# A change to a kernel

A Trainium2 kernel in raw Bass. Each change is traced through the code before it is run; then its result is given, and at the end why.

## The inputs

From the reference program:

~~~python
D_MODEL = 1024
BATCH = 1
SEQ = 128
DEPTH = 2
DEC_BATCH = 1
DEC_SEQ = 512
PAST_LEN = 128
GRID_W = 64
HEAD_DIM = 64
N_DIR = 2
ATT_WIDTH = 3 * D_MODEL // 8
ATT_HEADS = ATT_WIDTH // HEAD_DIM
ATT_KV_HEADS = 2
ATT_GROUP = ATT_HEADS // ATT_KV_HEADS
KV_WIDTH = ATT_KV_HEADS * HEAD_DIM
WINDOW = 128
ATT_BLOCK = 128
ATT_SCALE = HEAD_DIM ** -0.5
ROPE_BASE = 10000.0
SSD_WIDTH = 3 * D_MODEL // 8
SSD_HEADS = SSD_WIDTH // HEAD_DIM
SSD_STATE = 64
SSD_GROUPS = 2
SSD_CONV = 5
SSD_CHUNK = 128
SSD_CONV_CH = SSD_WIDTH + 2 * SSD_GROUPS * SSD_STATE
RWKV_WIDTH = D_MODEL // 4
RWKV_HEADS = RWKV_WIDTH // HEAD_DIM
RWKV_W_RANK = 64
RWKV_A_RANK = 64
RWKV_G_RANK = 128
RWKV_COLS = 3 * RWKV_WIDTH + RWKV_W_RANK + RWKV_A_RANK + RWKV_G_RANK
RWKV_GN_EPS = 64e-5
RWKV_SPLITS = (RWKV_WIDTH, 2 * RWKV_WIDTH, 3 * RWKV_WIDTH, 3 * RWKV_WIDTH + RWKV_W_RANK, 3 * RWKV_WIDTH + RWKV_W_RANK + RWKV_A_RANK)
IN_COLS = sum(IN_SIZES)
DEEPNORM_ALPHA = (2 * DEPTH) ** 0.25
~~~

The reference program's inputs, by name, type and shape:

~~~text
x_prompt: float32 [1, 128, 1024]
x_sample: float32 [1, 512, 1024]
cache_k: float32 [1, 2, 128, 2, 64]
cache_v: float32 [1, 2, 128, 2, 64]
state_ssd: float32 [1, 2, 2, 6, 64, 64]
state_rwkv: float32 [1, 2, 2, 4, 64, 64]
c: float32 [1, 1024]
c_ctx: float32 [1024]
w_mod: float32 [2, 1024, 6144]
b_mod: float32 [2, 6144]
w_in: float32 [2, 1024, 2700]
w_out: float32 [2, 1024, 1024]
attn_sink: float32 [2, 6]
ssd_conv_w: float32 [2, 5, 640]
ssd_conv_b: float32 [2, 640]
ssd_dt_bias: float32 [2, 2, 6]
ssd_a_log: float32 [2, 2, 6]
ssd_d: float32 [2, 6]
ssd_norm_w: float32 [2, 384]
rwkv_mu: float32 [2, 1024]
rwkv_w0: float32 [2, 2, 256]
rwkv_w_up: float32 [2, 2, 64, 256]
rwkv_a0: float32 [2, 2, 256]
rwkv_a_up: float32 [2, 2, 64, 256]
rwkv_g_up: float32 [2, 128, 256]
rwkv_k_k: float32 [2, 256]
rwkv_k_a: float32 [2, 256]
rwkv_r_k: float32 [2, 4, 64]
rwkv_gn_w: float32 [2, 256]
rwkv_gn_b: float32 [2, 256]
ln1_w: float32 [2, 1024]
ln1_b: float32 [2, 1024]
ln2_w: float32 [2, 1024]
ln2_b: float32 [2, 1024]
ffn_w_in: float32 [2, 1024, 5632]
ffn_w_out: float32 [2, 2816, 1024]
~~~

## The kernel

This version passes the check below. Parts that the changes do not touch are left out, as marked.

~~~python
from contextlib import ExitStack
import numpy as np
import concourse.bass as bass
import concourse.mybir as mybir
ALU = mybir.AluOpType
ACT = mybir.ActivationFunctionType
F32 = mybir.dt.float32
F32R = mybir.dt.float32r
AX = mybir.AxisListType
P = 128
D = 1024
KT = D // P
DEPTH = 2
CTX = 128
# ... lines 15 to 20 stand in the diff
ATT_H = 6
ATT_T = 3
SSD_H = 6
# ... lines 24 to 26 left out
ALPHA = (2 * DEPTH) ** 0.25
# ... lines 28 to 32 left out
TQ, TK_, TV, TZ, TX, TB, TC, TR, TKK, TVV, TWA, TG = 0, 3, 4, 5, 8, 11, 12, 13, 15, 17, 19, 20
N_IN = 21
PW = TOK + 6
CTX0, LAT0 = 2, CTX + 4
# ... lines 37 to 47 stand in the diff
                     ("w0", 4), ("a0", 4), ("kk", 2), ("ka", 2), ("rk", 2), ("gnw", 2), ("gnb", 2),
                     ("ln1w", 8), ("ln1b", 8), ("ln2w", 8), ("ln2b", 8)):
    VEC[_name] = _n
# ... lines 51 to 56 left out
                     ("bprev", P), ("bnext", P), ("cos", LAT), ("sin", LAT), ("reset", TOK), ("eps", 4)):
    CON[_name] = _n
    _n += _cols
# ... lines 60 to 92 stand in the diff
    for name, size in sizes:
        out[name] = at
        at += size
    assert at <= SCR_SIZE, at
    return out
SA_ = place(("vt", 640), ("e", 2048), ("et", 2048), ("osb", 384), ("rot", 1024), ("nm", 30), ("mx", 30),
            ("sum", 30), ("es", 30), ("den", 30), ("nms", 30))
# ... lines 100 to 111 left out
    def sig(self, ins, sem):
        ins.then_inc(sem, 1)
        self.count[id(sem)] = self.count.get(id(sem), 0) + 1
        self.last = (sem, self.count[id(sem)])
    def own(self, ins):
        self.sig(ins, self.own_sem)
    def hold(self):
        self.eng.wait_ge(*self.last)
def build(nc, stream, xin, consts, conds, bmods, vecs, rows, kctx, vctx, lora, gup, ssd0, rwkv0,
          y_out, k_out, v_out, ssd_out, rwkv_out):
    ctx = ExitStack()
    with ctx:
# ... lines 124 to 143 left out
        bm = sb("bm", [P, DEPTH, MOD_T])
        row = sb("row", [P, NROW + ATT_H])
        kc = sb("kc", [P, CTX])
# ... lines 147 to 149 left out
        mod = sb("mod", [P, MOD_T, 2])
        cond = sb("cond", [P, KT, 2])
# ... lines 152 to 159 left out
        ps = ctx.enter_context(nc.psum_tensor("ps", [P, 8, 512], F32))
        psf = ps[:].rearrange("p b n -> p (b n)")
        pflat = proj[:].rearrange("p t n -> p (t n)")
        def C(name, n=P, j=0):
            a = CON[name] + j * n
            return con[:, a:a + n]
# ... lines 166 to 171 stand in the diff
        def S(where, name, n, a=0):
            a = where[name] + a
# ... lines 174 to 199 left out
        s_modps = sem("s_modps")
        s_mod = sem("s_mod")
# ... lines 202 to 222 left out
        a_ot = sem("a_ot")
        a_out = sem("a_out")
# ... lines 225 to 248 left out
        c_yf = sem("c_yf")
# ... lines 250 to 302 left out
        order = stream_order()
        NS = len(order)
# ... lines 305 to 311 left out
        def done(n):
            l, i = divmod(n, N_DENSE)
            return D_DOWN * l + i + 1
        def freed(n):
            l, i = divmod(n, N_DENSE)
# ... lines 317 to 321 left out
        def wait_pair_free(eng, n):
            l, i = divmod(n, N_DENSE)
# ... lines 324 to 345 left out
        OTOK = pflat[:, TR * PW:TR * PW + 1280].rearrange("p (c n) -> p c n", c=NCH)
# ... lines 347 to 361 left out
        for n, (kind, l, i) in enumerate(order):
            if kind == "mod":
                mods += 1
                used_by.append((s_modps, mods))
            else:
                dense_slots += 1
                used_by.append((s_wlow, dense_slots))
                split_slots.append((n, kind, l, i))
        PER_DENSE = IN_SLOTS + OUT_SLOTS + UP_SLOTS + DOWN_PAIRS * DOWN_PARTS
        def slot_read(q):
            n, kind, l, i = split_slots[q]
            if kind == "down":
                mp, part = divmod(i, DOWN_PARTS)
                return s_hid_used, (DOWN_PAIRS * l + mp) * FFN_T + min(KT * part + KT, FFN_T)
            first = {"in": D_IN, "out": D_OUT, "up": D_UP}[kind]
            return s_dense, D_DOWN * l + first + 2 * i + 2
        split_after = {KT - 3: 1, 2 * KT - 3: 2, FFN_T - 1: 3}
        def mod_to_h(e):
            g, k = divmod(e, KT)
# ... lines 381 to 383 left out
        def _(sp):
            sp.dma_start(con[:], consts).then_inc(s_const, 16)
            sp.dma_start(cond[:], conds).then_inc(s_const, 16)
            sp.dma_start(bm[:], bmods).then_inc(s_const, 16)
            for n in range(NS):
                if n == MOD_FIRST // 2:
# ... lines 390 to 394 left out
            for k in range(KT):
                sp.wait_ge(s_ln, 8 * (2 * DEPTH - 1) + k + 1)
                sp.dma_start(y_out[:, k], xt[:, k]).then_inc(s_y, 16)
            sp.wait_ge(s_y, 16 * KT)
            sp.wait_ge(s_out, 64 * DEPTH)
        @block.tensor
        def _(pe):
            tr = Track(pe, s_pe)
            mm = nc.tensor.matmul
# ... lines 404 to 407 left out
            def take(l, i):
                n = order.index(("mod", l, i))
                pe.wait_ge(s_slot[n % RING], 16 * (n // RING + 1))
# ... lines 411 to 427 stand in the diff
                dense_slot[0] += 1
                pe.wait_ge(s_wlow, q + 1)
                return q % 2
            def terms(out, a_hi, a_lo, b_hi, b_lo, first, last):
                mm(out, a_hi, b_hi, start=first, stop=False)
                mm(out, a_lo, b_hi, start=False, stop=False)
                return mm(out, a_hi, b_lo, start=False, stop=last)
            def dense(n, w, col, first=None):
                wait_pair_free(pe, n)
                acc = pair(n % 2)
# ... lines 438 to 463 stand in the diff
            def attention(l):
                for c in range(NCH):
                    ins = tp(psf[:, P * c:P * c + P], ch(TV, c))
                tr.sig(ins, a_v)
                for t in range(4):
                    if t >= 2:
                        pe.wait_ge(a_rope, 4 * l + t - 1)
                    tr.sig(mm(bank(2 + t % 2), C("perm"), proj[:, TQ + t, CTX:TOK], start=True, stop=True),
# ... lines 472 to 477 left out
                def scores(u):
                    qb, t = divmod(u, ATT_T)
# ... lines 480 to 485 left out
                    for hh in range(2):
# ... lines 487 to 490 left out
                        ins = mm(ps[:, b, 0:CTX], q, own, start=True, stop=True)
                        if blocks:
                            a = CTX + P * blocks[0]
                            ins = mm(ps[:, b, P:P + P * len(blocks)], q,
                                     proj[r, TK_, a:a + P * len(blocks)], start=True, stop=True)
                    tr.sig(ins, a_score)
                def turn(u):
                    qb, t = divmod(u, ATT_T)
# ... lines 499 to 501 left out
                    for hh in range(2):
                        for j in range(1 + len(keys(qb))):
                            ins = tp(ps[:, 4 + hh, P * j:P * j + P],
                                     S(SA_, "e", P, 1024 * (u % 2) + 512 * hh + P * j))
                    tr.sig(ins, a_tr)
                def values(u):
                    qb, t = divmod(u, ATT_T)
# ... lines 509 to 512 left out
                    for hh in range(2):
                        for j in range(1 + len(blocks)):
# ... lines 515 to 518 left out
                            ins = mm(bank(6, HD, P * t + HD * hh),
                                     S(SA_, "et", P, 1024 * (u % 2) + 512 * hh + P * j), v,
                                     start=(j == 0), stop=(j == len(blocks)))
                    tr.sig(ins, a_pv)
                def out(qb):
                    pe.wait_ge(a_on, 5 * l + qb + 1)
                    if qb:
                        pe.wait_ge(a_out, 5 * l + qb)
                    for t in range(ATT_T):
                        ins = tp(bank(7, P, P * t), S(SA_, "osb", P, P * t))
                    tr.sig(ins, a_ot)
                scores(0)
# ... lines 531 to 540 stand in the diff
                sm = SS_["small"]
                af, ab = scr[:, sm:sm + 30], scr[:, sm + 30:sm + 60]
                mm(bank(4, 30, 0), C("incf"), af, start=True, stop=True)
                mm(bank(4, 30, 30), C("incb"), ab, start=True, stop=True)
                mm(bank(4, 30, 60), C("strb"), af, start=True, stop=True)
                mm(bank(4, 30, 90), C("strf"), ab, start=True, stop=True)
                ins = mm(bank(4, 60, 120), C("ones"), scr[:, sm:sm + 60], start=True, stop=True)
                tr.sig(ins, c_cum)
                for c in range(NCH):
# ... lines 550 to 553 left out
                    for i, t in enumerate((TX, TX + 1, TX + 2, TB)):
                        ins = tp(bank(c % 2, P, P * i), ch(t, c))
                    tr.sig(ins, c_tr)
# ... lines 557 to 563 stand in the diff
                    for g in range(2):
# ... lines 565 to 570 stand in the diff
                        pe.wait_ge(c_ea, 5 * l + c)
                    for g in range(2):
                        mm(bank(2 + g, 384), C("strb"), S(SS_, "cs", 384, 384 * g), start=True, stop=False)
                        ins = mm(bank(2 + g, 384), C("strf"), S(SS_, "cs", 384, 768 + 384 * g),
# ... lines 575 to 579 left out
                    if c:
                        pe.wait_ge(c_ytok, 5 * l + c)
                        for g in range(2):
                            r = slice(HD * g, HD * g + HD)
                            for d in range(2):
# ... lines 585 to 590 stand in the diff
                        for d in range(2):
# ... lines 592 to 597 stand in the diff
                    for t in range(3):
                        ins = tp(bank(7, P, P * t), S(SS_, "y", P, P * t))
# ... lines 600 to 606 stand in the diff
                pe.wait_ge(c_xb, 5 * l + c + 1)
                pe.wait_ge(c_xe, 5 * l + c + 1)
                if c >= 2:
                    pe.wait_ge(c_cs, 5 * l + c - 1)
                for g in range(2):
                    for d in range(2):
                        ins = mm(ps[HD * g:HD * g + HD, 2 + c % 2, 192 * d:192 * d + 192],
                                 S(SS_, "xb", HD, 512 * c + 384 + HD * g),
                                 S(SS_, "xd", 192, 384 * d + 192 * g), start=True, stop=True)
                tr.sig(ins, c_st)
            def rwkv_features(l):
                pe.wait_ge(r_act, 2 * l + 2)
# ... lines 619 to 631 stand in the diff
                    for w in range(2):
# ... lines 633 to 645 stand in the diff
                for c in range(NCH):
                    for hp in range(2):
                        ins = tp(psf[:, 256 * c + P * hp:256 * c + P * hp + P], ch(TVV + hp, c))
                tr.sig(ins, r_v)
                for i in range(NCH):
                    cs = (0, 0) if i == 0 else (i, NCH - i)
                    for d in range(2):
# ... lines 653 to 660 left out
                        for w in range(2):
                            for hp in range(2):
                                for par in range(2):
                                    r = slice(HD * par, HD * par + HD)
                                    ins = mm(bank(2 * w + par, 256, 256 * hp),
# ... lines 666 to 668 left out
                    for d in range(2):
                        n = 10 * l + 2 * i + d
                        pe.wait_ge(r_mt0, n + 1)
                        for q in range(4):
                            ins = tp(bank(5 + 2 * d, P, P * q), S(SR_, "mt", P, 512 * d + P * q))
                        tr.sig(ins, r_m0ps)
                    for j in range(1, 7):
                        for d in range(2):
# ... lines 677 to 683 left out
                            for q in range(4):
                                ins = mm(bank(4 + 2 * d, P, P * q), lv_(d)[:, P * q:P * q + P],
                                         S(SR_, "m", P, 512 * d + P * q), start=True, stop=True)
                            tr.sig(ins, r_xps)
                        for d in range(2):
                            n = 10 * l + 2 * i + d
                            pe.wait_ge(r_xsb, x_count(l, i, d, j))
                            if j < 6:
                                for q in range(4):
                                    ins = mm(bank(5 + 2 * d, P, P * q), S(SR_, "mt", P, 512 * d + P * q),
                                             S(SR_, "x", P, 512 * d + P * q), start=True, stop=True)
                                tr.sig(ins, r_mps)
                            for q in range(4):
                                ins = mm(bank(4 + 2 * d, P, P * q), S(SR_, "x", P, 512 * d + P * q),
                                         S(SR_, "mt", P, 512 * d + P * q), start=True, stop=True)
                            tr.sig(ins, r_mps)
                    for d in range(2):
                        pe.wait_ge(r_gsb, 4 * (5 * l + i + 1))
                        for w in range(2):
                            for hp in range(2):
                                ins = tp(bank(d, P, 256 * w + P * hp),
# ... lines 705 to 708 left out
                    for par in range(2):
                        r = slice(HD * par, HD * par + HD)
                        for d in range(2):
                            for hp in range(2):
                                o = bank(2 + par, HD, HD * (2 * d + hp))
                                if i:
                                    mm(o, op_blocks(1, d, hp)[r, cs[d], 0:P],
                                       s0(d, hp)[r], start=True, stop=False)
                                ins = mm(o, S(SR_, "gk", P, 1024 * d + 512 * par + 256 * hp),
# ... lines 718 to 723 left out
                    for par in range(2):
                        for d in range(2):
                            for hp in range(2):
                                k = 4 * par + 2 * d + hp
                                ins = mm(bank(0, HD, HD * k),
# ... lines 729 to 732 left out
                    for par in range(2):
                        for d in range(2):
                            for hp in range(2):
# ... lines 736 to 738 left out
                                mm(o, S(SR_, "tok", HD, a + 256),
                                   VTOK[:, cs[d], HD * (2 * hp + par):HD * (2 * hp + par) + HD],
                                   start=True, stop=False)
                                ins = mm(o, S(SR_, "tok", HD, a), xs(1, HD, HD * k), start=False, stop=True)
                    tr.sig(ins, r_sps)
                    for par in range(2):
                        r = slice(HD * par, HD * par + HD)
                        for d in range(2):
                            for hp in range(2):
# ... lines 748 to 750 left out
                                if i:
                                    mm(o, op_blocks(1, d, hp)[r, cs[d], P:2 * P], s0(d, hp)[r],
                                       start=True, stop=False)
                                mm(o, S(SR_, "gk", P, a),
                                   VTOK[:, cs[d], HD * (2 * hp + par):HD * (2 * hp + par) + HD],
                                   start=(i == 0), stop=False)
                                ins = mm(o, S(SR_, "gb", P, a), xs(1, HD, HD * k), start=False, stop=True)
                    tr.sig(ins, r_ops2)
# ... lines 759 to 769 stand in the diff
                        t = 2 * i + j
                        if t < N_IN:
                            dense(base + t, w, P * j, first=(3 * l * KT if t == 0 else None))
                        else:
                            wait_pair_free(pe, base + t)
                            for c in range(NCH):
                                for k in range(KT):
                                    ins = terms(psf[:, 1024 + 12 * c:1024 + 12 * c + 12],
                                                xh[:, k, P * c:P * c + P], xl[:, k, P * c:P * c + P],
# ... lines 779 to 787 stand in the diff
                ssd(l)
                bar()
# ... lines 790 to 793 left out
                for i in range(OUT_SLOTS):
                    w = take_split()
                    for j in range(2):
                        dense(base + D_OUT + 2 * i + j, w, P * j,
                              first=((3 * l + 1) * KT if i == 0 and j == 0 else None))
                norm(2 * l, base + D_UP - 1)
                for i in range(UP_SLOTS):
                    w = take_split()
# ... lines 802 to 809 stand in the diff
                        wait_pair_free(pe, base + D_DOWN + 2 * i + j)
                    for k in range(FFN_T):
                        if k % KT == 0:
                            w = take_split()
                        e = (DOWN_PAIRS * l + i) * FFN_T + k
# ... lines 815 to 821 stand in the diff
                        tr.sig(ins, s_hid_used)
                norm(2 * l + 1, base + D_DOWN + 5)
                bar()
        @block.scalar
        def _(act):
# ... lines 827 to 841 left out
            def evict(n, out):
                act.wait_ge(s_dense, done(n))
                acc = pair(n % 2)
# ... lines 845 to 847 left out
                if padded(i):
                    tr.own(nc.scalar.copy(proj[:, i, CTX0:CTX0 + CTX], acc[:, 0:CTX]))
                    ins = nc.scalar.copy(proj[:, i, LAT0:LAT0 + LAT], acc[:, CTX:TOK])
# ... lines 851 to 853 left out
            def modulate(k, which, e):
# ... lines 855 to 857 left out
                for c, (a, b) in ((1, (CTX, TOK)), (0, (0, CTX))):
                    ins = A(rawh[:, k % 2, a:b], xt[:, k, a:b], ACT.Identity, bias=mod[:, sh + k, c:c + 1],
                            scale=mod[:, sc + k, c:c + 1])
# ... lines 861 to 865 left out
            def gated(n, k, gate, group, pr=None):
# ... lines 867 to 874 left out
                acc = pair(pr)
                tr.own(A(t2[:, k % 2, CTX:TOK], acc[:, CTX:TOK], ACT.Copy, scale=mod[:, gate + k, 1:2]))
                tr.sig(A(t2[:, k % 2, 0:CTX], acc[:, 0:CTX], ACT.Copy, scale=mod[:, gate + k, 0:1]),
                       s_free[n % 2])
            def norm(group, modulate_next):
# ... lines 880 to 885 left out
                tr.sig(A(rstd[:], pair(3), ACT.Sqrt, bias=C("eps", 1)), s_std)
# ... lines 887 to 891 left out
            tr.sig(A(cond[:], cond[:], ACT.Silu), s_cond)
            act.wait_ge(s_x, 16)
            act.wait_ge(s_mod, 1)
# ... lines 895 to 898 left out
            def attention(l):
                act.wait_ge(a_v, l + 1)
                tr.sig(nc.scalar.copy(S(SA_, "vt", 640), psf[:, 0:640]), a_vt)
                def nk(u):
                    qb = u // 3
                    if qb == 0:
                        return CTX
                    n = qb - 1
                    return P * (2 + min(n + 1, 3) - max(n - 1, 0))
                def exps(u):
                    qb, t = divmod(u, ATT_T)
# ... lines 910 to 912 left out
                    for hh in range(2):
                        k = 6 * qb + 2 * t + hh
                        ins = A(S(SA_, "e", nk(u), 1024 * (u % 2) + 512 * hh), ps[:, 2 * (u % 2) + hh, 0:nk(u)],
                                ACT.Exp, bias=S(SA_, "nm", 1, k), scale=SCALE, accum_out=S(SA_, "sum", 1, k))
# ... lines 917 to 920 left out
                for u in range(15):
                    qb, t = divmod(u, ATT_T)
# ... lines 923 to 936 left out
            def out(l, qb):
                act.wait_ge(a_ot, 5 * l + qb + 1)
                tr.sig(nc.scalar.copy(mix[:, 0:ATT_T, P * qb:P * qb + P],
                                      bank(7, 384).rearrange("p (t n) -> p t n", t=3)), a_out)
            def ssd(l):
                for t in range(5):
                    act.wait_ge(c_conv, 5 * l + t + 1)
                    cv = S(SS_, "ea", 646, 646 * (t % 2))
                    tr.own(A(T(TX + t)[:, 0:CTX], cv[:, CTX0:CTX0 + CTX], ACT.Silu))
                    tr.sig(A(T(TX + t)[:, CTX:TOK], cv[:, LAT0:LAT0 + LAT], ACT.Silu), c_silu)
# ... lines 947 to 976 left out
                tr.sig(A(rstd[:], pair(0), ACT.Sqrt, bias=C("eps", 1), scale=D / 384.0), c_std)
            def rwkv_features(l):
# ... lines 979 to 987 left out
                for hp in range(2):
                    act.wait_ge(r_gps, 2 * l + hp + 1)
                    tr.sig(nc.scalar.copy(mix[:, 6 + hp], pair(2)), r_g)
                    act.wait_ge(r_kps, 2 * l + hp + 1)
                    tr.sig(A(t2[:, hp], pair(3), ACT.Sqrt, bias=C("eps", 1, 1)), r_kstd)
                for i, (d, hp) in enumerate(RW_UNITS):
                    for w, name in enumerate(("w0", "a0")):
                        act.wait_ge(r_wps, 8 * l + 2 * i + w + 1)
                        tr.sig(A(S(ST_, "sw" if w == 0 else "sa", TOK, TOK * i), pair(w), ACT.Sigmoid,
                                 bias=V(name, i)), r_sig)
# ... lines 998 to 1009 left out
            def rwkv_scan(l):
                act.wait_ge(r_v, l + 1)
                tr.sig(nc.scalar.copy(VTOK.rearrange("p c n -> p (c n)"), psf[:, 0:1280]), r_vt)
                for i in range(NCH):
# ... lines 1014 to 1018 left out
                    tr.sig(nc.scalar.copy(S(SR_, "tok", 1024), psf[:, 0:1024]), r_tk)
# ... lines 1020 to 1024 left out
                tr.sig(A(sq, OTOK.rearrange("p c n -> p (c n)"), ACT.Square), r_ovar)
# ... lines 1026 to 1028 left out
            for l in range(DEPTH):
                base = N_DENSE * l
                q0 = PER_DENSE * l
                for t in range(N_IN):
                    evict(base + t, T(t))
                    if t % 2 == 1 and t // 2 + 2 < IN_SLOTS:
# ... lines 1035 to 1037 left out
                tr.sig(nc.scalar.copy(dtr[:].rearrange("p c n -> p (c n)"), psf[:, 1024:1084]), s_free[1])
# ... lines 1039 to 1048 left out
                act.wait_ge(s_mod, 2 * l + 2)
# ... lines 1050 to 1052 left out
                q0 += IN_SLOTS
# ... lines 1054 to 1061 left out
                for i in range(FFN_T):
                    n = base + D_UP + 2 * i
                    act.wait_ge(s_dense, done(n))
                    tr.sig(A(T(i), pair(0), ACT.Silu), s_free[0])
                    split_high(q0 + 2 + i)
                q0 += UP_SLOTS
# ... lines 1068 to 1084 left out
                if l + 1 < DEPTH:
# ... lines 1086 to 1089 left out
                if l + 1 < DEPTH:
                    act.wait_ge(s_mod, 2 * (l + 1) + 1)
                norm(2 * l + 1, 0 if l + 1 < DEPTH else None)
                bar()
        @block.vector
        def _(dve):
# ... lines 1096 to 1101 left out
            def own(ins):
                tr.own(ins)
                tr.hold()
# ... lines 1105 to 1111 stand in the diff
            def split_low(q):
                if q >= len(split_slots):
# ... lines 1114 to 1120 left out
            def residual(group, first, k):
                dve.wait_ge(*freed(first + k))
                tr.sig(v.scalar_tensor_tensor(xt[:, k], xt[:, k], ALPHA, t2[:, k % 2], ALU.mult, ALU.add), s_res)
            def norm(group, w, b, h_event):
                dve.wait_ge(s_mu, group + 1)
                for k in range(KT):
                    tr.sig(v.tensor_tensor(xt[:, k], xt[:, k], pair(2), ALU.subtract), s_cen)
                dve.wait_ge(s_std, group + 1)
                own(v.reciprocal(rstd[:], rstd[:]))
                for k in range(KT):
                    own(v.tensor_tensor(xt[:, k], xt[:, k], rstd[:], ALU.mult))
                    tr.sig(v.tensor_scalar(xt[:, k], xt[:, k], V(w, k), V(b, k), ALU.mult, ALU.add), s_ln)
# ... lines 1133 to 1136 left out
            def attention(l):
                for t in range(4):
                    x = proj[:, TQ + t, CTX:TOK]
# ... lines 1140 to 1143 left out
                    tr.sig(v.tensor_tensor(x, x, rot, ALU.add), a_rope)
                own(v.tensor_scalar(row[:, 30:36], row[:, 0:6], -1.0, None, ALU.mult))
                def maxima(u):
                    qb, t = divmod(u, ATT_T)
                    dve.wait_ge(a_score, 15 * l + u + 1)
                    b = 2 * (u % 2)
                    nk = CTX
                    if qb:
# ... lines 1152 to 1154 left out
                        for there, at, name in ((n > 0, P, "bprev"), (n < 3, nk - P, "bnext")):
                            if there:
                                o = ps[:, b:b + 2, at:at + P]
                                own(v.tensor_tensor(o, o, C(name).unsqueeze(1).broadcast_to([P, 2, P]), ALU.add))
# ... lines 1159 to 1162 left out
                    if t == 2:
                        k = 6 * qb
                        tr.hold()
                        tr.sig(v.tensor_tensor(S(SA_, "nms", 6, k), S(SA_, "nm", 6, k), row[:, 0:6], ALU.add), a_nms)
                def normalise(qb):
                    k = 6 * qb
                    dve.wait_ge(a_es, 5 * l + qb + 1)
                    own(v.tensor_tensor(S(SA_, "den", 6, k), S(SA_, "sum", 6, k), S(SA_, "es", 6, k), ALU.add))
# ... lines 1171 to 1184 left out
            def ssd(l):
                for t in range(5):
# ... lines 1187 to 1190 left out
                    own(v.tensor_scalar(cv, x[:, 0:642], V("convw", t), V("convb", t), ALU.mult, ALU.add))
                    for k in range(1, CONV):
                        ins = v.scalar_tensor_tensor(cv, x[:, k:k + 642], V("convw", 5 * k + t), cv,
                                                     ALU.mult, ALU.add)
# ... lines 1195 to 1202 left out
                own(v.tensor_tensor(x5, dtr[:], row[:, 6:18].unsqueeze(1).broadcast_to([P, NCH, 12]), ALU.add))
# ... lines 1204 to 1206 left out
                own(v.tensor_scalar(z, e, 2.0, None, ALU.add))
# ... lines 1208 to 1211 left out
                for c in (15, 13, 11, 9, 7, 5, 3):
                    own(v.scalar_tensor_tensor(q, q, 1.0 / c, z, ALU.add, ALU.mult))
                own(v.scalar_tensor_tensor(q, q, 1.0, e, ALU.add, ALU.mult))
                own(v.scalar_tensor_tensor(dt_, q, 2.0, x, ALU.mult, ALU.add))
# ... lines 1216 to 1238 left out
                for step in range(3):
                    for d in range(2):
# ... lines 1241 to 1247 left out
                        own(v.tensor_tensor(new, new, S(SS_, "cs0", 192, 384 * c + 192 * d), ALU.add))
                tr.sig(v.tensor_copy(X(630, 1), X(600, 1)), c_sp)
                for c in range(NCH):
# ... lines 1251 to 1273 left out
                    if c:
# ... lines 1275 to 1283 left out
                        own(v.tensor_tensor(y, S(SS_, "t1", 384), S(SS_, "t1", 384, 384), ALU.add))
                        tr.sig(v.tensor_tensor(y, y, bank(4, 384), ALU.add), c_ytok)
# ... lines 1286 to 1288 left out
                    for t in range(3):
                        ins = v.scalar_tensor_tensor(mix[:, 3 + t, P * c:P * c + P], ch(TX + t, c), V("d", t),
                                                     bank(7, P, P * t), ALU.mult, ALU.add)
                        if t < 2:
                            tr.own(ins)
                    tr.sig(ins, c_yf)
# ... lines 1295 to 1299 left out
                for t in range(3):
                    own(v.scalar_tensor_tensor(mix[:, 3 + t], mix[:, 3 + t], V("normw", t), rstd[:],
                                               ALU.mult, ALU.mult))
            def rwkv_features(l):
                tr.own(v.tensor_scalar(mus[:, 8:16], V("mu", 0, 8), 0.5, None, ALU.mult))
                tr.own(v.tensor_scalar(mus[:, 16:18], V("ka", 0, 2), -1.0, 1.0, ALU.mult, ALU.add))
                tr.sig(v.tensor_scalar(mus[:, 0:8], V("mu", 0, 8), -1.0, 1.0, ALU.mult, ALU.add), r_mu)
                tr.hold()
                for t in range(8):
# ... lines 1309 to 1311 left out
                    for i, (o, n, f) in enumerate(((0, CTX, 0), (CTX, LAT, LAT0 - CTX0))):
                        ins = v.scalar_tensor_tensor(T(TR + t)[:, o:o + n], S(ST_, "sw", n, a + f),
                                                     mus[:, 8 + t:9 + t], S(ST_, "kk", n, a + f),
                                                     ALU.mult, ALU.add)
# ... lines 1316 to 1320 left out
                for hp in range(2):
                    own(v.tensor_scalar(kk[:, hp], T(TKK + hp), V("kk", hp), None, ALU.mult))
# ... lines 1323 to 1327 left out
                for u, (hp, d) in enumerate((hp, d) for hp in range(2) for d in range(2)):
# ... lines 1329 to 1334 left out
                    if d == 0:
                        own(v.tensor_tensor_scan(L, C("reset", TOK), sw, 0.0, ALU.mult, ALU.add))
                    else:
                        own(v.tensor_tensor_scan(L[:, ::-1], C("reset", TOK), sw[:, ::-1], 0.0, ALU.mult, ALU.add))
# ... lines 1339 to 1351 left out
                    if d == 1:
# ... lines 1353 to 1355 left out
                        own(v.tensor_tensor(kd0, kd0, kd1, ALU.add))
                        tr.sig(v.scalar_tensor_tensor(T(TWA + hp), kd0, V("rk", hp), T(TR + hp),
                                                      ALU.mult, ALU.mult), r_bon)
                for hp in range(2):
                    dve.wait_ge(r_bps, 2 * l + hp + 1)
                    tr.sig(v.tensor_tensor(T(TWA + hp), pair(2 + hp), T(TVV + hp), ALU.mult), r_bv)
            def rwkv_scan(l):
                own(v.memset(OTOK, 0.0))
                sx, s0x = S(SR_, "s", 256), S(SR_, "s0", 256)
                for i in range(NCH):
# ... lines 1366 to 1402 left out
                    if i:
                        own(v.tensor_tensor(sx, s0x, bank(1, 256), ALU.add))
# ... lines 1405 to 1416 left out
                    for d in range(2):
                        o = OTOK[:, cs[d]].rearrange("p (h a n) -> p a h n", h=2, a=2)
                        for par in range(2):
                            ins = v.tensor_tensor(o[:, par], o[:, par],
                                                  bank(2 + par, P, P * d).rearrange("p (h n) -> p h n", h=2),
                                                  ALU.add)
# ... lines 1423 to 1426 left out
                o20 = OTOK.rearrange("p c (h n) -> p (c h) n", h=4)
                mu, var = S(SR_, "small", 20), S(SR_, "small", 20, 20)
                own(v.tensor_reduce(mu, o20, AX.X, ALU.add))
# ... lines 1430 to 1432 left out
                tr.sig(v.tensor_reduce(var, S(SR_, "gb", 1280).rearrange("p (a n) -> p a n", a=20), AX.X, ALU.add),
                       r_osq)
                dve.wait_ge(r_ostd, l + 1)
                own(v.reciprocal(var, var))
                tr.sig(v.tensor_tensor(o20, o20, var.unsqueeze(2).broadcast_to([P, 20, HD]), ALU.mult), r_on)
# ... lines 1438 to 1444 stand in the diff
            modulation(0, 0, 16)
            for k in range(KT):
                input_low(k, k, rawh[:, k % 2])
            split_low(0)
            split_low(1)
            for l in range(DEPTH):
# ... lines 1451 to 1463 stand in the diff
                bar()
                for k in range(KT):
                    input_low(k, (3 * l + 1) * KT + k, mix[:, k])
                q0 += IN_SLOTS
# ... lines 1468 to 1475 left out
                for i in range(FFN_T):
                    n = N_DENSE * l + D_UP + 2 * i
                    dve.wait_ge(s_dense, done(n + 1))
# ... lines 1479 to 1486 stand in the diff
                        e = (DOWN_PAIRS * l + i) * FFN_T + k
                        dve.wait_ge(s_hid_high, e + 1)
# ... lines 1489 to 1496 left out
                if l + 1 < DEPTH:
# ... lines 1498 to 1500 left out
                norm(2 * l + 1, "ln2w", "ln2b", (3 * l + 3) * KT if l + 1 < DEPTH else None)
                bar()
        @block.gpsimd
        def _(pool):
# ... lines 1505 to 1510 left out
            def own(ins):
                tr.own(ins)
                tr.hold()
# ... lines 1514 to 1518 left out
            def pads():
                for a in (0, CTX0 + CTX, LAT0 + LAT):
# ... lines 1521 to 1561 left out
            def rwkv_features(l):
                for t in range(8):
                    if t >= 2:
                        pool.wait_ge(r_shift, 8 * l + t - 1)
                    tr.sig(g_.tensor_tensor(S(ST_, "sw", 642, 642 * (t % 2)), proj[:, TR + t, 1:643],
                                            proj[:, TR + t, 3:645], ALU.add), r_sum)
                pool.wait_ge(r_kk, 2 * l + 2)
                for u, (hp, d) in enumerate((hp, d) for hp in range(2) for d in range(2)):
# ... lines 1570 to 1575 left out
                    own(g_.tensor_scalar(kd, sa, V("ka", hp), mus[:, 16 + hp:17 + hp], ALU.mult, ALU.add))
# ... lines 1577 to 1602 left out
            for l in range(DEPTH):
# ... lines 1604 to 1607 left out
                pool.dma_start(k_out[l], proj[:, TK_, 0:CTX]).then_inc(s_out, 16)
                pool.dma_start(v_out[l], proj[:, TV, 0:CTX]).then_inc(s_out, 16)
# ... lines 1610 to 1658 left out
def kernel(**inputs):
# ... lines 1660 to 1687 left out
    order = stream_order()
# ... lines 1689 to 1724 left out
~~~

## The check

Each version is built for the chip and then run in the instruction-level simulator with its race detector on. The run must end, and the outputs must be finite and agree with the reference within bounds. A version can fail by a data race, a semaphore race, a deadlock, NaN or inf, wrong values, a read of memory that it has not written, or a refusal by the build. The simulator fills memory that was never written with NaN and refuses most reads of bytes that still belong to an earlier tile.

## Change 1, to the kernel above

~~~diff
--- before.py
+++ after.py
@@ -15,6 +15,7 @@
 LAT = 512
 TOK = CTX + LAT
 NCH = TOK // P
+HALVES = ((0, TOK // 2), (TOK // 2, TOK))
 GRID_W = 64
 HD = 64
 ROPE_BASE = 10000.0
@@ -37,11 +38,10 @@
 SLOT = 8 * 256
 RING = 2
 MOD_T = 48
+MOD_AT = 384
 MOD_SLOTS = 24
 MOD_FIRST = 8
 IN_SLOTS, OUT_SLOTS, UP_SLOTS, DOWN_PAIRS, DOWN_PARTS = 11, 4, FFN_T, 4, 3
-MOD_AFTER_IN = [2, 2, 2, 2, 2, 1, 1, 1, 1, 1, 1]
-assert sum(MOD_AFTER_IN) == MOD_SLOTS - MOD_FIRST
 VEC = {}
 _n = 0
 for _name, _cols in (("convw", CONV * 5), ("convb", 5), ("d", 3), ("normw", 3), ("mu", 8),
@@ -60,33 +60,17 @@
 NCON = _n
 NROW = ATT_H + 4 * SSD_H
 N_SMALL = 7
-def use_order():
+def stream_order():
     use = [("mod", 0, i) for i in range(MOD_FIRST)]
     for l in range(DEPTH):
-        m = MOD_FIRST
-        for i in range(IN_SLOTS):
-            use.append(("in", l, i))
-            for _ in range(MOD_AFTER_IN[i]):
-                use.append(("mod", l, m))
-                m += 1
+        use += [("in", l, i) for i in range(IN_SLOTS)]
+        use += [("mod", l, i) for i in range(MOD_FIRST, MOD_SLOTS)]
+        if l + 1 < DEPTH:
+            use += [("mod", l + 1, i) for i in range(MOD_FIRST)]
         use += [("out", l, i) for i in range(OUT_SLOTS)]
-        for i in range(UP_SLOTS):
-            use.append(("up", l, i))
-            if l + 1 < DEPTH and i % 2 == 0 and i // 2 < MOD_FIRST:
-                use.append(("mod", l + 1, i // 2))
+        use += [("up", l, i) for i in range(UP_SLOTS)]
         use += [("down", l, i) for i in range(DOWN_PAIRS * DOWN_PARTS)]
     return use
-def stream_order():
-    use = use_order()
-    dense = [u for u in use if u[0] != "mod"]
-    order, seen = [], 0
-    for u in use:
-        if u[0] == "mod":
-            order.append(u)
-        else:
-            order += dense[:2] if seen == 0 else dense[seen + 1:seen + 2]
-            seen += 1
-    return order
 SCR_SIZE = 11776
 def place(*sizes):
     at, out = 0, {}
@@ -166,6 +150,8 @@
         def V(name, j=0, n=1):
             return vc[:, VEC[name] + j:VEC[name] + j + n]
         def pair(i):
+            return psf[:, 1024 * i + 192:1024 * i + 832]
+        def chunks(i):
             return psf[:, 1024 * i + 384:1024 * i + 1024]
         def bank(i, n=512, a=0):
             return ps[:, i, a:a + n]
@@ -411,17 +397,16 @@
                 return ring[:, n % RING]
             def tp(out, in_):
                 return nc.tensor.transpose(out, in_, C("ident"))
-            def mod_slot(l, i):
+            def mod_tile(l, t):
+                i, j = divmod(t, 2)
                 w = take(l, i)
-                if i == 0:
-                    if l:
-                        pe.wait_ge(s_mod, 2 * l)
-                for j in range(2):
-                    for k in range(KT):
-                        a = 2 * (2 * i + j)
-                        ins = mm(bank(4, 2, a), w[:, k, P * j:P * j + P], cond[:, k, :],
-                                 start=(k == 0), stop=(k == KT - 1))
-                tr.sig(ins, s_modps)
+                if t == 0 and l:
+                    pe.wait_ge(s_mod, 2 * l)
+                for k in range(KT):
+                    ins = mm(bank(7, 2, MOD_AT + 2 * t), w[:, k, P * j:P * j + P], cond[:, k, :],
+                             start=(k == 0), stop=(k == KT - 1))
+                if j == 1:
+                    tr.sig(ins, s_modps)
             dense_slot = [0]
             def take_split():
                 q = dense_slot[0]
@@ -438,26 +423,26 @@
                 for k in range(KT):
                     if first is not None:
                         pe.wait_ge(s_h, first + k + 1)
-                    for a, b in ((CTX, TOK), (0, CTX)):
+                    for a, b in HALVES:
                         ins = terms(acc[:, a:b], wh[:, w, k, col:col + P], wl[:, w, k, col:col + P],
                                     xh[:, k, a:b], xl[:, k, a:b], k == 0, k == KT - 1)
                 tr.sig(ins, s_dense)
             pe.wait_ge(s_const, 48)
             pe.wait_ge(s_cond, 1)
-            for i in range(MOD_FIRST):
-                mod_slot(0, i)
+            for t in range(2 * MOD_FIRST):
+                mod_tile(0, t)
             def norm(n, last):
                 pe.wait_ge(*freed(last))
                 pe.wait_ge(*freed(last - 1))
                 for k in range(KT):
                     pe.wait_ge(s_res, KT * n + k + 1)
-                    for a, b in ((CTX, TOK), (0, CTX)):
+                    for a, b in HALVES:
                         ins = mm(pair(2)[:, a:b], C("ones"), xt[:, k, a:b], start=(k == 0),
                                  stop=(k == KT - 1))
                 tr.sig(ins, s_mu)
                 for k in range(KT):
                     pe.wait_ge(s_sq, KT * n + k + 1)
-                    for a, b in ((CTX, TOK), (0, CTX)):
+                    for a, b in HALVES:
                         ins = mm(pair(3)[:, a:b], C("ones"), t2[:, k % 2, a:b], start=(k == 0),
                                  stop=(k == KT - 1))
                     tr.sig(ins, s_var)
@@ -531,10 +516,14 @@
                 for u in range(15):
                     if u + 1 < 15:
                         scores(u + 1)
+                    mod_tile(l, 2 * MOD_FIRST + 2 * u)
                     turn(u)
+                    mod_tile(l, 2 * MOD_FIRST + 2 * u + 1)
                     values(u)
                     if u % 3 == 0 and u:
                         out(u // 3 - 1)
+                mod_tile(l, MOD_T - 2)
+                mod_tile(l, MOD_T - 1)
                 out(4)
             def ssd(l):
                 pe.wait_ge(c_a, l + 1)
@@ -557,7 +546,11 @@
                     if c:
                         states(l, c - 1)
                 states(l, NCH - 1)
+                def mod_next(t):
+                    if l + 1 < DEPTH and t < 2 * MOD_FIRST:
+                        mod_tile(l + 1, t)
                 for c in range(NCH):
+                    mod_next(4 * c)
                     pe.wait_ge(c_xb, 5 * l + 5)
                     if c:
                         pe.wait_ge(c_cbm, 5 * l + c)
@@ -565,6 +558,7 @@
                         r = slice(HD * g, HD * g + HD)
                         ins = mm(bank(g, P), ch(TB, c)[r], ch(TC, c)[r], start=True, stop=True)
                     tr.sig(ins, c_cb)
+                    mod_next(4 * c + 1)
                     pe.wait_ge(c_rh, 5 * l + c + 1)
                     pe.wait_ge(c_cs, 5 * l + 5)
                     if c:
@@ -585,6 +579,7 @@
                                 mm(bank(5 + g, 192, 192 * d), ch(TC, c)[r],
                                    scr[r, SS_["sp"] + 960 * d + 192 * c:SS_["sp"] + 960 * d + 192 * c + 192],
                                    start=True, stop=True)
+                    mod_next(4 * c + 2)
                     pe.wait_ge(c_g, 5 * l + c + 1)
                     pe.wait_ge(c_xd, 5 * l + c + 1)
                     for hh in range(SSD_H):
@@ -592,6 +587,7 @@
                             ins = mm(bank(4, HD, HD * hh), S(SS_, "g", P, 768 * d + P * hh),
                                      S(SS_, "xd", HD, 384 * d + HD * hh), start=(d == 0), stop=(d == 1))
                     tr.sig(ins, c_y)
+                    mod_next(4 * c + 3)
                     pe.wait_ge(c_ytok, 5 * l + c + 1)
                     if c:
                         pe.wait_ge(c_yf, 5 * l + c)
@@ -600,7 +596,7 @@
                     tr.sig(ins, c_yt)
                 for t in range(3):
                     pe.wait_ge(c_sq, 3 * l + t + 1)
-                    for a, b in ((CTX, TOK), (0, CTX)):
+                    for a, b in HALVES:
                         ins = mm(pair(0)[:, a:b], C("ones"), t2[:, t % 2, a:b], start=(t == 0), stop=(t == 2))
                     tr.sig(ins, c_var)
             def states(l, c):
@@ -619,13 +615,13 @@
                 for hp in range(2):
                     if hp:
                         pe.wait_ge(r_g, 2 * l + 1)
-                    for a, b in ((CTX, TOK), (0, CTX)):
+                    for a, b in HALVES:
                         ins = mm(pair(2)[:, a:b], gu[:, P * hp:P * hp + P], T(TG)[:, a:b], start=True, stop=True)
                     tr.sig(ins, r_gps)
                     pe.wait_ge(r_ksq, 2 * l + hp + 1)
                     if hp:
                         pe.wait_ge(r_kstd, 2 * l + 1)
-                    for a, b in ((CTX, TOK), (0, CTX)):
+                    for a, b in HALVES:
                         ins = mm(pair(3)[:, a:b], C("blk"), t2[:, hp, a:b], start=True, stop=True)
                     tr.sig(ins, r_kps)
                 for i, (d, hp) in enumerate(RW_UNITS):
@@ -633,13 +629,13 @@
                         if i:
                             pe.wait_ge(r_sig, 8 * l + 2 * (i - 1) + w + 1)
                         r = slice(HD * w, HD * w + HD)
-                        for a, b in ((CTX, TOK), (0, CTX)):
+                        for a, b in HALVES:
                             ins = mm(pair(w)[:, a:b], lo[r, d, P * hp:P * hp + P], T(TWA)[r, a:b],
                                      start=True, stop=True)
                         tr.sig(ins, r_wps)
                 for hp in range(2):
                     pe.wait_ge(r_bon, 2 * l + hp + 1)
-                    for a, b in ((CTX, TOK), (0, CTX)):
+                    for a, b in HALVES:
                         ins = mm(pair(2 + hp)[:, a:b], C("blk"), T(TWA + hp)[:, a:b], start=True, stop=True)
                     tr.sig(ins, r_bps)
             def rwkv_scan(l):
@@ -759,11 +755,10 @@
                 pe.wait_ge(r_on, l + 1)
                 for c in range(NCH):
                     for hp in range(2):
-                        ins = tp(pair(hp)[:, P * c:P * c + P], OTOK[:, c, P * hp:P * hp + P])
+                        ins = tp(chunks(hp)[:, P * c:P * c + P], OTOK[:, c, P * hp:P * hp + P])
                 tr.sig(ins, r_otps)
             for l in range(DEPTH):
                 base = N_DENSE * l
-                m = MOD_FIRST
                 for i in range(IN_SLOTS):
                     w = take_split()
                     for j in range(2):
@@ -779,9 +774,6 @@
                                                 wh[:, w, k, P:P + 12], wl[:, w, k, P:P + 12],
                                                 k == 0, k == KT - 1)
                             tr.sig(ins, s_dense)
-                    for _ in range(MOD_AFTER_IN[i]):
-                        mod_slot(l, m)
-                        m += 1
                 bar()
                 attention(l)
                 bar()
@@ -802,8 +794,6 @@
                     for j in range(2):
                         dense(base + D_UP + 2 * i + j, w, P * j,
                               first=((3 * l + 2) * KT if i == 0 and j == 0 else None))
-                    if l + 1 < DEPTH and i % 2 == 0 and i // 2 < MOD_FIRST:
-                        mod_slot(l + 1, i // 2)
                 for i in range(DOWN_PAIRS):
                     accs = [pair(down_pair(i) + j) for j in range(2)]
                     for j in range(2):
@@ -815,7 +805,7 @@
                         pe.wait_ge(s_hid, e + 1)
                         for j in range(2):
                             col = P * j
-                            for a, b in ((CTX, TOK), (0, CTX)):
+                            for a, b in HALVES:
                                 ins = terms(accs[j][:, a:b], wh[:, w, k % KT, col:col + P],
                                             wl[:, w, k % KT, col:col + P], xh[:, hid_at(i, k), a:b],
                                             xl[:, hid_at(i, k), a:b], k == 0, k == FFN_T - 1)
@@ -1105,7 +1095,7 @@
             def modulation(l, a, b):
                 first = a == 0
                 dve.wait_ge(s_modps, MOD_SLOTS * l + (MOD_FIRST if first else MOD_SLOTS))
-                own(v.tensor_tensor(mod[:, a:b, :], bank(4, 2 * (b - a), 2 * a).rearrange("p (t c) -> p t c", c=2),
+                own(v.tensor_tensor(mod[:, a:b, :], bank(7, 2 * (b - a), MOD_AT + 2 * a).rearrange("p (t c) -> p t c", c=2),
                                     bm[:, l, a:b].unsqueeze(2).broadcast_to([P, b - a, 2]), ALU.add))
                 s = (8, 16) if first else (32, 40)
                 tr.sig(v.tensor_scalar(mod[:, s[0]:s[1], :], mod[:, s[0]:s[1], :], 1.0, None, ALU.add), s_mod)
@@ -1438,7 +1428,7 @@
                 dve.wait_ge(r_otps, l + 1)
                 for hp in range(2):
                     y = S(SR_, "gb", TOK, TOK * hp)
-                    own(v.tensor_scalar(y, pair(hp), V("gnw", hp), V("gnb", hp), ALU.mult, ALU.add))
+                    own(v.tensor_scalar(y, chunks(hp), V("gnw", hp), V("gnb", hp), ALU.mult, ALU.add))
                     own(v.tensor_tensor(y, y, T(TWA + hp), ALU.add))
                     own(v.tensor_tensor(mix[:, 6 + hp], mix[:, 6 + hp], y, ALU.mult))
             dve.wait_ge(s_const, 48)
@@ -1451,13 +1441,15 @@
                 q0 = PER_DENSE * l
                 for i in range(2, IN_SLOTS):
                     split_low(q0 + i)
-                modulation(l, 16, MOD_T)
                 bar()
                 dve.wait_ge(s_small, 16 * N_SMALL * (l + 1))
                 attention(l)
                 bar()
+                modulation(l, 2 * MOD_FIRST, MOD_T)
                 ssd(l)
                 bar()
+                if l + 1 < DEPTH:
+                    modulation(l + 1, 0, 2 * MOD_FIRST)
                 rwkv_features(l)
                 bar()
                 rwkv_scan(l)
@@ -1479,8 +1471,6 @@
                     dve.wait_ge(s_free[0], n // 2 + 1)
                     tr.sig(v.tensor_tensor(T(i), T(i), pair(1), ALU.mult), s_free[2])
                     split_low(q0 + 2 + i)
-                if l + 1 < DEPTH:
-                    modulation(l + 1, 0, 16)
                 q0 += UP_SLOTS
                 for i in range(DOWN_PAIRS):
                     for k in range(FFN_T):
~~~

### Trace

1. Inventory, in diff order.
- `HALVES` = (0,320),(320,640) replaces the (128,640),(0,128) column split.
- `MOD_AT = 384`; `MOD_AFTER_IN` goes.
- `stream_order` becomes: per layer, 11 in slots, mods 8..23, the next layer's mods 0..7, then out, up and down.
- `pair(i)` moves to psf 1024i+192..1024i+832. `chunks(i)` keeps the old 1024i+384..1024i+1024.
- `mod_slot` becomes `mod_tile(l, t)`, writing bank 7 from column 384 + 2t instead of bank 4; `s_modps` is raised at odd t.
- `dense`, `norm`, the ssd variance, `rwkv_features` and down use `HALVES`.
- `attention` issues mod tiles 16..47; the ssd loop issues the next layer's tiles 0..15.
- The `OTOK` transposes and their `tensor_scalar` reader use `chunks`.
- The in and up loops lose their mod slots.
- `modulation` reads bank 7; its calls move to the start of ssd and the start of `rwkv_features`.

2. Does a half cross a bank? For pair 0, columns 0..320 land at 192..512 in bank 0 and 320..640 at 512..832 in bank 1. The same holds for every pair, since 1024i is a multiple of two banks. Each matmul is 320 wide, within 512, and in one bank. Each half has its own bank, so `start` at k=0 in one half does not clear the other half's bits.

3. Would the 128-wide OTOK transposes straddle a bank under the new `pair`? They use `chunks`: c=0 at 384..512, c=1..4 at 512..1024. The reader `v.tensor_scalar(y, chunks(hp), ...)` takes the same range. That closes it.

4. dt output: `psf[:, 1024 + 12 * c...]` occupies bank 2, columns 0..59. Pair 1 now begins at 1216, with `wait_pair_free(pe, base + t)` before the writes. There is no overlap.

5. Weight stream and deadlock. Attention consumes tiles 16+2u and 17+2u for u=0..14, giving 16..45, then 46 and 47. That is mods 8..23, 16 slots. ssd consumes 4c..4c+3 for c=0..4, cut at t<16, so mods 0..7 of layer l+1. Both match the stream order. The same slot is taken for t even and odd, and it is released only at j==1 by `tr.sig(ins, s_modps)`, so no half is overwritten. In the last layer neither side has next-layer mods. Dense slots keep their order. The ACT and SP split lines are partly left out, but the printed DVE loops split in slots 2..10 before the first `bar()`, and no printed wait demands an out slot before the mods finish.

6. Modulation counts. `modulation(l,16,48)` waits 24l+24: 24 for layer 0, reached after attention. `modulation(l+1,0,16)` waits 24+8=32, reached in ssd of layer 0. For layer 1 it then waits 48. `mod_tile(1,0)` waits `s_mod` 2, given by the second modulation of layer 0, at the head of DVE's ssd. PE's ssd loop needs later DVE results anyway, so there is no cycle.

7. Are the mod columns overwritten before reading? Columns are 384..479. Pair 3 takes bank 7 columns 0..319; attention's `out` takes `bank(7, P, P * t)`, columns 0..383; ssd's final transposes are the same. Bytes are disjoint. Each eight-matmul mod group runs without another bank 7 group between, so the `start` clears in PSUM damage no open sum. `chunks(3)` is never used (hp is 0 or 1).

8. Bytes are disjoint, but is bank 7 touched by two engines at once? The Trainium skill's PSUM page says a TensorE write and a ScalarE or VectorE read in the same bank and 32-partition quadrant collide even at disjoint columns, and that PSUM must be guarded by bank × quadrant. All these accesses span 128 partitions.

9. Attention, u=3: PE issues `out(0)`, three transposes into bank 7, `tr.sig(ins, a_ot)`. ACT runs `act.wait_ge(a_ot, 5 * l + qb + 1)` and `nc.scalar.copy(mix..., bank(7, 384)...)`, then `a_out`. PE waits for `a_out` only inside `out(qb)`, `if qb: pe.wait_ge(a_out, 5 * l + qb)`. At u=4 PE does `scores(5)`, then `mod_tile(l, 24)`, writing bank 7 columns 432..433. Its only printed waits are `s_slot` and, for t=0 in later layers, `s_mod`. The waits of `scores` are in left-out lines; score banks 2 and 3 for u=5 were last used by u=3, whose exps must precede `turn(3)` and hence `out(0)`, so reuse of those banks does not require the copy to be done. The printed code has no line that orders the copy before the mod matmuls. The mirror holds after u=6, 9 and 12.

10. PE's side of the ssd loop can be followed on printed lines from the `c_yt` transposes to tile 4. At c=0 PE ends with transposes into bank 7 and `c_yt`. DVE then runs `v.scalar_tensor_tensor(mix[:, 3 + t...], ..., bank(7, P, P * t), ...)` for t=0,1,2 and raises `c_yf`. PE's next iteration, c=1, begins with `mod_next(4)`, which is `mod_tile(1, 4)`: bank 7 columns 392..393. Next come `pe.wait_ge(c_xb, 5 * l + 5)`, already met, and tiles 5, 6 and 7. The wait `pe.wait_ge(c_yf, 5 * l + c)` stands after `mod_next(4 * c + 3)`. Tile 4 comes directly after the `c_yt` transposes, while DVE is only starting its reads. Could a ring wait order it? `s_slot` counts a weight DMA that depends on earlier `s_modps`, not on DVE's read. It gives no order.

11. Did the earlier placement avoid this? Bank 4 in the in phase had pairs 0 and 1 in banks 0..3 as neighbours. The bank 4 read by `modulation` was ordered with later writes through `s_h`. The overlap is new with bank 7.

12. Other bank 7 neighbours. `modulation(l, 16, 48)` at ssd start: PE waits `c_a`, whose source is in left-out lines. `modulation(l + 1, 0, 16)` against pair 3 in `rwkv_features`: PE waits `r_ksq`, whose producer is not printed, though it depends on kk that DVE makes after the modulation. No fault is concluded there.

13. Weighing. Numbers, counts and stream order hold, so values would be right if banks did not matter. The first unordered pair is in layer 0's attention: PE's mod matmuls into bank 7 against ACT's copy of bank 7 after `out(0)`. The same kind recurs in ssd against DVE, with PE's side from the `c_yt` transposes to tile 4 printed. The forecast is a PSUM bank conflict reported as a data race; the remaining doubt is whether the detector works by bank rather than by byte.

Verdict before the run: it fails with a data race (chance of passing: 20 in 100).

### Result

The version failed with a data race.

~~~text
PsumBankConflict: PSUM bank conflict (core 0): Activation READ(ps) and the earlier PE WRITE(ps) both use PSUM bank 7, partitions 0-31, and nothing orders them: the earlier instruction is PE instruction #1380 and engine Activation is only synchronized with PE instructions through #1370.
Prior Instruction I-1841 :  PE Matmult out=[dt.float32@ps_set+4016:[[4096, 128], [1, 2]]] in=[dt.float32@cond_set+10:[[16, 128], [1, 2]], dt.float32@ring_set+3328:[[4096, 128], [1, 128]]] start_tensor_calc=False stop_tensor_calc=False tile_size=(128, 128) tile_position=(0, 0) 
Current Instruction I-15525 : ACT TensorCopy wait:S[a_ot]>=1 out=[dt.float32@mix_54_set:[[5120, 128], [640, 3], [1, 128]]] in=[dt.float32@ps_set+3584:[[4096, 128], [1, 384]]]  update:S[a_out]++1
~~~

## Trying a fix

Step 9 found this. PE #1380 writes offset 4016, bank 7 column 432: tile 24 at u=4, k=5. Activation's a_ot>=1 copy is ordered only through #1370, the last out(0) transpose. A wait on a_out must precede that tile; step 10's ssd twin needs c_yf.

~~~diff
--- before.py
+++ after.py
@@ -517,4 +517,6 @@
                     if u + 1 < 15:
                         scores(u + 1)
+                    if u > 1 and u % 3 == 1:
+                        pe.wait_ge(a_out, 5 * l + u // 3)
                     mod_tile(l, 2 * MOD_FIRST + 2 * u)
                     turn(u)
@@ -549,4 +551,6 @@
                 def mod_next(t):
                     if l + 1 < DEPTH and t < 2 * MOD_FIRST:
+                        if t and t % 4 == 0:
+                            pe.wait_ge(c_yf, 5 * l + t // 4)
                         mod_tile(l + 1, t)
                 for c in range(NCH):
~~~

The waits at u=4, 7, 10, 13 count copies 1 to 4, and those at t=4, 8, 12 count DVE's c_yf 1 to 3, so no mod tile writes bank 7 during a read. The new risk is deadlock, but scores(u+1) is issued first, and the message shows the copy needs nothing from PE after #1370. Left-out ACT and DVE lines, or another hidden bank 7 pair, leave some doubt. Chance of passing: 87 in 100.

The patched version passed the check.

The run passes with both waits in; neither hunk was tested alone, and the patched version was not run on a chip. The patch cures the order. It gives up overlap: `turn(4)` now also stands behind the copy. `out`'s own `a_out` wait becomes redundant. That #1370 is the last transpose rests on left-out lines of `scores` issuing no PE instruction, and the message speaks for the first copy, not all four.

## Why change 1 failed

The deciding rule is bank × quadrant, from the Trainium skill's PSUM page: disjoint columns give no protection. Before the change, attention's writes to bank 7 were the transposes of `out`, and its `a_out` wait was enough.

On a chip the page measured TensorE writes against ScalarE reads at disjoint columns: `PSUM_COLLISION`, and colliding reads mostly get wrong data. Harm follows whenever the two overlap in time (not run here).

The trace in hindsight. Step 9 decided it. Step 10's race, tiles such as 4, 8 and 12 against DVE's `bank(7, P, P * t)` reads, was not reported by a run of its own; the patched version waits `c_yf` before each of these three.
Step 11 is false in part: "The bank 4 read by `modulation` was ordered with later writes through `s_h`". The removed `modulation(l, 16, MOD_T)` stood directly before `bar()`, which ordered it.
Step 12 left the ssd-start read to unprinted lines, but step 6's `s_mod` 2 wait orders layer 0's tile writes after it. The order of the `rwkv_features` read still rests on left-out lines; the patched version adds no wait there, and its pass reports no conflict. The results settle step 13's doubt: the check goes by bank.

To carry over. When a matmul output moves into spare columns of a PSUM bank, list every other engine's read or write of that bank in the same 32-partition quadrants, and find, for each, the wait that orders it before or after the new write; disjoint columns do not replace that wait.
